# A change to a kernel

A Trainium2 kernel in raw Bass. Each change is traced through the code before it is run; then its result is given, and at the end why.

## The inputs

From the reference program:

~~~python
D_MODEL = 2048
BATCH = 1
SEQ = 256
DEPTH = 2
HEAD_DIM = 128
N_SB_HEADS = D_MODEL // (2 * HEAD_DIM)
N_FOX_HEADS = D_MODEL // (2 * HEAD_DIM)
SB_WIDTH = N_SB_HEADS * HEAD_DIM
FOX_WIDTH = N_FOX_HEADS * HEAD_DIM
IN_WIDTH = 3 * SB_WIDTH + 3 * FOX_WIDTH + N_FOX_HEADS
N_MLA_HEADS = 16
Q_LORA_RANK = 512
KV_LORA_RANK = 512
QK_NOPE_DIM = 128
QK_ROPE_DIM = 64
QK_HEAD_DIM = QK_NOPE_DIM + QK_ROPE_DIM
V_HEAD_DIM = 128
DOWN_WIDTH = Q_LORA_RANK + KV_LORA_RANK + QK_ROPE_DIM
D_FF = 4 * D_MODEL
BLOCK_Q = 128
ROPE_THETA = 10000.0
EPS = 1e-6
FORGET_BIAS_CENTER = 3.0
N_EVEN = (DEPTH + 1) // 2
N_ODD = DEPTH // 2
kernel_name = "hybrid_stickbreak_fox_mla_sqrelu"
_drawn_inputs = setup_inputs
def setup_inputs(seed: int = 0) -> dict:
    key = jax.random.key(seed)
    ks = jax.random.split(key, 24)
    def dense(k, shape, fan_in):
        return jax.random.normal(k, shape, jnp.float32) * (fan_in ** -0.5)
    def gain(k, shape):
        return 1.0 + 0.02 * jax.random.normal(k, shape, jnp.float32)
    x = jax.random.normal(ks[0], (BATCH, SEQ, D_MODEL), jnp.float32)
    offsets = jax.random.randint(ks[1], (BATCH, 1), 0, 2048, dtype=jnp.int32)
    positions = offsets + jnp.arange(SEQ, dtype=jnp.int32)[None, :]
    return {
        "x": x,
        "positions": positions,
        "ln_mix_g": gain(ks[2], (DEPTH, D_MODEL)),
        "ln_mlp_g": gain(ks[3], (DEPTH, D_MODEL)),
        "sf_w_in": dense(ks[4], (N_EVEN, D_MODEL, IN_WIDTH), D_MODEL),
        "sf_b_f": FORGET_BIAS_CENTER + 0.1 * jax.random.normal(ks[5], (N_EVEN, N_FOX_HEADS), jnp.float32),
        "fox_q_g": gain(ks[6], (N_EVEN, HEAD_DIM)),
        "fox_k_g": gain(ks[7], (N_EVEN, HEAD_DIM)),
        "sf_w_o": dense(ks[8], (N_EVEN, SB_WIDTH + FOX_WIDTH, D_MODEL), SB_WIDTH + FOX_WIDTH),
        "mla_w_down": dense(ks[9], (N_ODD, D_MODEL, DOWN_WIDTH), D_MODEL),
        "mla_q_a_g": gain(ks[10], (N_ODD, Q_LORA_RANK)),
        "mla_kv_a_g": gain(ks[11], (N_ODD, KV_LORA_RANK)),
        "mla_w_uq": dense(ks[12], (N_ODD, Q_LORA_RANK, N_MLA_HEADS * QK_HEAD_DIM), Q_LORA_RANK),
        "mla_w_ukv": dense(ks[13], (N_ODD, KV_LORA_RANK, N_MLA_HEADS * (QK_NOPE_DIM + V_HEAD_DIM)), KV_LORA_RANK),
        "mla_q_g": gain(ks[14], (N_ODD, QK_HEAD_DIM)),
        "mla_k_g": gain(ks[15], (N_ODD, QK_HEAD_DIM)),
        "mla_w_o": dense(ks[16], (N_ODD, N_MLA_HEADS * V_HEAD_DIM, D_MODEL), N_MLA_HEADS * V_HEAD_DIM),
        "mlp_w_up": dense(ks[17], (DEPTH, D_MODEL, D_FF), D_MODEL),
        "mlp_w_down": dense(ks[18], (DEPTH, D_FF, D_MODEL), D_FF),
    }
def setup_inputs(seed=0):
    import zlib
    import numpy as np
    out = dict(_drawn_inputs(seed))
    spreads = {}
    factors = {'ln_mix_g': 3.981,
     'sf_b_f': 40.848,
     'fox_q_g': 8.0,
     'fox_k_g': 8.0,
     'mla_q_a_g': 8.0,
     'mla_kv_a_g': 8.0,
     'mla_q_g': 8.0,
     'mla_k_g': 8.0}
    for name, (base, spread) in spreads.items():
        noise = np.random.default_rng([zlib.crc32(name.encode()), seed]).standard_normal(out[name].shape)
        drawn = base * np.exp(spread * noise) if base else spread * noise
        out[name] = __import__('jax').numpy.asarray(drawn.astype(out[name].dtype))
    for name, factor in factors.items():
        out[name] = (out[name] * factor).astype(out[name].dtype)
    return out
~~~

## The kernel

This version passes the check below. Parts that the changes do not touch are left out, as marked.

~~~python
from contextlib import ExitStack
import math
import numpy as np
import concourse.bass as bass
from concourse import mybir
F32 = mybir.dt.float32
F32R = mybir.dt.float32r
I32 = mybir.dt.int32
ALU = mybir.AluOpType
ACT = mybir.ActivationFunctionType
AX_X = mybir.AxisListType.X
P = 128
T = 256
TT = T // P
D = 2048
KT = D // P
HD = 128
NHG = 8
D_FF = 8192
NB = D_FF // D
RANK = 512
NOPE, ROPE = 128, 64
HALF = ROPE // 2
# ... lines 24 to 29 left out
N = 512
AHEAD = 4
# ... lines 32 to 51 stand in the diff
    for c in range(4):
        second.append((f"o{c}", "cols", full("mla_w_o", c * N)))
    return first, second
MIX0, MIX1 = plan_chunks()
FAST_QUADS = 0, 1, 3, 4, 6, 7
PLAIN_QUADS = 2, 5
# ... lines 58 to 74 left out
    first = block_load(layer, b0) + 20 + 2 * l
    return (first, first + 1) if first % SLOTS != SLOTS - 1 else (first + 1, first)
def block_plan(layer, b0):
    load = block_load(layer, b0)
# ... lines 79 to 95 left out
    def put(n, kind, load, half, count=0):
        out[n] = (kind, load, half, kind in ("raw", "b22") and load not in seen, count)
        if kind in ("raw", "b22"):
# ... lines 99 to 109 left out
PIECES = all_pieces()
# ... lines 111 to 114 left out
        for _, kts, _, _, width in loads:
# ... lines 116 to 119 left out
def shape_of(n):
    return SHAPES.get(n, (2, N))
# ... lines 122 to 125 left out
        n += 2 * len(loads)
    return out
# ... lines 128 to 133 stand in the diff
LAST_TURNS = tuple(quad_at(8) + j for j in (3, 5, 7))
LAST_TURN_BANK = 0, 4, 6
GAIN_COL = (0, 32, 16, 48)
# ... lines 137 to 139 left out
def rows_bank(no):
    return 2 * ((no if no < len(ROWS0) else no - len(ROWS0)) % 2)
# ... lines 142 to 145 left out
def plan_steps():
    plan = {}
# ... lines 148 to 162 stand in the diff
    for e in range(4):
        at(min(o + e + 3, o + 5), ("out", 12 + e))
# ... lines 165 to 175 left out
    at(AT0["q2"] + 3, ("cum", 0))
    at(13, ("sines", 0))
# ... lines 178 to 185 stand in the diff
    for g in range(8):
        b = [AT1[f"ukv{g + i}"] if g + i < 8 else AT1["o0"] for i in range(2)]
# ... lines 188 to 207 left out
    for at_, chunks in ((AT0, MIX0), (AT1, MIX1)):
        for name, kind, loads in chunks:
            if name == "q0":
# ... lines 211 to 219 stand in the diff
    plan[AT1["o0"] - 1].sort(key=lambda step: ("turn", "rows", "probs", "squares", "split").index(step[0]))
    for n in [*range(P_MIX0, P_MLP0), *range(P_MIX1, P_MLP1)]:
# ... lines 222 to 229 left out
def steps_after(n):
    return STEPS.get(n, [])
# ... lines 232 to 238 stand in the diff
            return ctx.enter_context(nc.sbuf_tensor(name, shape, dt))
        def sem(name):
            return ctx.enter_context(nc.semaphore(name))
# ... lines 242 to 244 left out
        raw = sb("raw", [P, SLOTS, 4 * N])
        halves = sb("halves", [P, SLOTS, 2, 2 * N], F32R)
        with nc.sbuf_tensor("sd_nat", [P, 4, 2, P], F32R) as sd_nat:
            pass
        nat = sb("nat", [P, 2, TT, N])
        with nc.sbuf_tensor("mix_r", [P, 8192], F32R) as mix_r:
            pass
        mix = sb("mix", [P, 8192])
# ... lines 253 to 258 left out
        ident = sb("ident", [P, P])
# ... lines 260 to 271 left out
        fl = sb("fl", [P, 3, TT, NHG])
# ... lines 273 to 276 left out
        rope_c = sb("rope_c", [P, 2, TT, ROPE])
        rope_s = sb("rope_s", [P, 2, TT, ROPE])
        kpe_ss = sb("kpe_ss", [P, TT])
        st = sb("st", [P, 4, 8])
# ... lines 281 to 283 left out
        r_tok = sb("r_tok", [P, TT])
# ... lines 285 to 290 left out
        v_tok = mix[:, 4096:6144].rearrange("p (b s n) -> p b s n", b=2, s=TT)
# ... lines 292 to 294 left out
        kv_tok = mix[:, 3072:6144].rearrange("p (b s h w n) -> p b s h w n", b=3, s=TT, h=2, w=2)
        q_tok = mix[:, 6144:6912].rearrange("p (s h n) -> p s h n", s=TT, h=2)
        k_tok = mix[:, 6912:7424].rearrange("p (s h n) -> p s h n", s=TT, h=2)
# ... lines 298 to 304 stand in the diff
        cum_i, cum_j = mix_r[:, 7168:7424], mix[:, 7424:7680]
        log_f4 = mix[:, 7680:7936].rearrange("p (s b n) -> p s b n", s=TT, b=4)
        pick = mix[:, 7936:7944]
        kpe = side[:, 0].rearrange("p (s n) -> p s n", s=TT)
        kpe_r = side[:, 1].rearrange("p (s n) -> p s n", s=TT)
        kpe_t = side[:, 2].rearrange("p (s n) -> p s n", s=TT)
# ... lines 311 to 328 left out
        psum = ctx.enter_context(nc.psum_tensor("psum", [P, 8, N], F32))
        SCORES, PROBS, OUT, TURN = psum[:, 4], psum[:, 5], psum[:, 6], psum[:, 7]
# ... lines 331 to 333 left out
        raw_loaded = [sem(f"raw_loaded{i}") for i in range(SLOTS)]
        x_loaded = [sem(f"x_loaded{s}") for s in range(FIRST)]
        first_turned, first_hi, first_split = sem("first_turned"), sem("first_hi"), sem("first_split")
        first_loaded = [sem(f"first_loaded{i}") for i in range(HALVED)]
# ... lines 338 to 343 stand in the diff
        right_read = sem("right_read")
        consts = sem("consts")
# ... lines 346 to 349 left out
        split_done = sem("split_done")
        x_added = sem("x_added")
# ... lines 352 to 358 stand in the diff
        turned, turn_read = sem("turned"), sem("turn_read")
        c_turned, c_hi, c_ready = sem("c_turned"), sem("c_hi"), sem("c_ready")
# ... lines 361 to 374 left out
        joint_copied, combined = sem("joint_copied"), sem("combined")
        half_summed, x_half, out_stored = sem("half_summed"), sem("x_half"), sem("out_stored")
# ... lines 377 to 384 stand in the diff
            kind, load, half, _, _ = PIECES[n]
            if kind == "b22":
                return raw[:, load % SLOTS, half * size + N:(half + 1) * size]
# ... lines 388 to 403 stand in the diff
                     (mla_kv_a_g.rearrange("a (k p) -> (a k) p", p=P), 38, 4),
                     (fox_q_g, 32, 1), (fox_k_g, 33, 1), (mla_q_g[:, 0:NOPE], 42, 1), (mla_k_g[:, 0:NOPE], 43, 1)]
        @block.sync
        def _(sp_):
            def free_slot(load, extra=0):
                if load >= SLOTS:
                    sp_.wait_ge(lo_done, LAST_OF[load - SLOTS] + 1 + extra)
                    if not isinstance(extra, int):
                        sp_.nop()
            def straight(chunks, load):
                for _, _, loads in chunks:
                    for matrix, kts, row, col, width in loads:
                        free_slot(load)
                        dst = raw[:, load % SLOTS, 0:kts * width].rearrange("p (k n) -> p k n", k=kts)
                        src = matrices[matrix][row:row + kts * P, col:col + width].rearrange("(k p) n -> p k n", p=P)
                        if load < HALVED:
                            sp_.dma_start(dst[:, 0:2], src[:, 0:2]).then_inc(first_loaded[load], 16)
# ... lines 421 to 426 stand in the diff
                        if load == HALVED:
                            load_x(FIRST - 1)
                        if load == 4:
                            for src, first, count in gain_rows:
                                sp_.dma_start(gain_in[1][first:first + count], src).then_inc(gains_loaded, 16)
                            sp_.dma_start(pos_i[:], positions[0].rearrange("(s p) -> p s", p=P),
                                          allow_slow_non_contiguous=True).then_inc(pos_loaded, 16)
                            for dst, src in ((rope_g[:, 0, :], mla_q_g[0, NOPE:QKD]),
                                             (rope_g[:, 1, :], mla_k_g[0, NOPE:QKD]), (b_f[:], sf_b_f[0])):
                                sp_.dma_start(dst, src.partition_broadcast(P)).then_inc(vecs_loaded, 16)
            def mlp_block(layer, b0):
                w_up, w_down = mlp_w_up[layer], mlp_w_down[layer]
                load0 = block_load(layer, b0)
                def fetch(load, src):
                    free_slot(load)
                    sp_.dma_start(raw[:, load % SLOTS].rearrange("p (k n) -> p k n", k=4),
                                  src.rearrange("(k p) n -> p k n", p=P)).then_inc(raw_loaded[load % SLOTS], 16)
# ... lines 444 to 480 left out
        def _(pool):
            made = [0]
            def own(ins):
                made[0] += 1
                ins.then_inc(const_step, 1)
                pool.wait_ge(const_step, made[0])
# ... lines 487 to 554 left out
            for g in range(8):
                pool.wait_ge(rows_read, ROWS1[f"uq{g}"] + 1)
# ... lines 557 to 581 left out
        def _(act):
            own_steps = [0]
            def own(ins):
                own_steps[0] += 1
                ins.then_inc(act_step, 1)
                act.wait_ge(act_step, own_steps[0])
            def split_hi(n):
                kind, load, half, first, count = PIECES[n]
                if load < HALVED and kind == "raw":
# ... lines 591 to 596 stand in the diff
                    act.wait_ge(pieces_used, n - SLOTS + 1)
                nc.scalar.copy(half_piece(n, 0), raw_piece(n)).then_inc(hi_done, 1)
            powers = [0]
            def power(m):
# ... lines 601 to 603 left out
                nc.scalar.activation(st[:, 2, 0:m], st[:, 3, 0:m], ACT.Exp, scale=-0.5).then_inc(rows_ln, 1)
            act.dma_start(gain_in[0], ln_mix_g.rearrange("l (k p) -> (l k) p", p=P)).then_inc(gain0_loaded, 16)
            act.preload_act_table_set("natural_log_exp_and_others")
            def square_x(tt):
# ... lines 608 to 644 left out
            def evict(dst, src, scale=None):
                if scale is None:
                    return nc.scalar.copy(dst, src)
                return nc.scalar.activation(dst, src, ACT.Copy, scale=scale)
            def square_rows(pairs):
                for src, junk, total, scale in pairs:
# ... lines 651 to 678 stand in the diff
            def late_squares(no):
                act.wait_ge(rows_read, no + 1)
                square_rows([(q_tok[:, tt, e], sq_tok[:, 2 * tt + e], st[:, 0, 2 * tt + e:1 + 2 * tt + e], None)
                             for tt in range(TT) for e in range(2)])
                power(8)
            def wide_rows(name, last_piece, no):
# ... lines 685 to 693 stand in the diff
                elif name[:2] == "uq":
                    if int(name[2]):
                        act.wait_ge(turned, 16 + 3 * int(name[2]))
                    if name != "uq7":
                        square_rows([(banks[tt][:, e * QKD:(e + 1) * QKD], sq_tok[:, 2 * tt + e],
                                      st[:, 0, 2 * tt + e:1 + 2 * tt + e], None) for tt in range(TT) for e in range(2)])
                elif name in ("q2", "k2", "q3", "k3"):
                    square_rows([(banks[tt][:, e * HD:(e + 1) * HD], mix[:, 6144 + (4 * tt + e) * HD:6144 + (4 * tt + e + 1) * HD],
                                  st[:, 0, 4 * tt + e:4 * tt + e + 1], r_tok[:, tt:tt + 1]) for tt in range(TT) for e in range(4)])
                for tt in range(TT):
# ... lines 704 to 715 stand in the diff
                        ins = evict(q_tok[:, tt].rearrange("p h n -> p (h n)"), banks[tt][:, 0:2 * QKD])
                return ins
            def cum():
                act.wait_ge(cum_done, 1)
                nc.scalar.copy(cum_i, TURN[:, 0:T]).then_inc(cum_hi, 1)
            def turn(t):
                if t < 16:
                    act.wait_ge(turned, t + 1)
                    g, what, half = t // 4, (t % 4) // 2, t % 2
                    dst = (qT, kT)[what][:, g % 2, 2 * half:2 * half + 2]
                    scale = ((SB_SCALE, None), (q_gain[:, 0:1], gains[:, 65:66]))[g // 2][what]
                    evict(dst, TURN.rearrange("p (h t) -> p h t", h=2), scale).then_inc(turn_read, 1)
            def turn_c(n):
                act.wait_ge(c_turned, n + 1)
                for i in range(2):
                    k = 2 * n + i
                    col = (70 if n < 2 else 66) + k % 4
# ... lines 733 to 735 left out
            def scores(n):
# ... lines 737 to 742 left out
                else:
                    act.wait_ge(max_ready, n - NHG + 1)
# ... lines 745 to 748 left out
            def probs(n):
# ... lines 750 to 753 left out
                else:
                    act.wait_ge(probs_turned, n + 1)
                    nc.scalar.copy(w_t(b), PROBS[:, 0:3 * P]).then_inc(probs_t, 1)
            def head_out(n):
                act.wait_ge(out_done, n + 1)
                if not out_on_pool(n):
                    nc.scalar.copy(a[:, n % KT, 0], head_bank(n)[:, 0:T]).then_inc(out_hi, 1)
                else:
                    if n >= 18:
                        act.wait_ge(out_ready, n - 1)
                    nc.scalar.copy(o_buf[:, n % 2], head_bank(n)[:, 0:T]).then_inc(out_copied, 1)
            def right_half(set_, end):
                act.wait_ge(pieces_used, end)
                nc.scalar.copy(s_buf, psum[:, 4 * set_:4 * set_ + 4, T:2 * T]).then_inc(right_read, 1)
            def mixer(chunks, start, rows_no, norm):
                n = start
                for name, kind, loads in chunks:
                    for j in range(2 * len(loads)):
                        for what, arg in steps_after(n):
# ... lines 773 to 776 left out
                            elif what == "turn_x":
                                if arg == 3:
                                    turned_x(norm - 1, 3, DOWN_BANK[3])
                                else:
                                    turned_x(norm, arg, out_bank(arg))
                            elif what == "rows":
# ... lines 783 to 790 stand in the diff
                                square_x(arg)
                            elif what == "first_x":
                                first_x(arg)
# ... lines 794 to 807 left out
            def token_sums_hi(no, i):
                act.wait_ge(a_step, 24 * no + 4 * i + 4)
                nc.scalar.copy(sd_of(i)[:, :, 0], a_sum).then_inc(sd_hi, 1)
            def mlp_block(layer, b0):
                base, no = block_base(layer, b0), block_no(layer, b0)
                for c in range(4):
# ... lines 814 to 822 left out
                    nc.scalar.copy(a[:, 4 * c:4 * c + 4, 0, :], y_buf).then_inc(y_hi, 1)
# ... lines 824 to 844 left out
        def _(dve):
            own_steps = [0]
            def own(ins):
                own_steps[0] += 1
                ins.then_inc(dve_step, 1)
                dve.wait_ge(dve_step, own_steps[0])
# ... lines 851 to 930 left out
            def first_r():
# ... lines 932 to 934 left out
                v.tensor_tensor(r_tok[:], st[:, 3, 0:TT], st[:, 2, 0:TT], ALU.mult).then_inc(r_ready, 1)
            def cum():
# ... lines 937 to 940 left out
                v.tensor_tensor(cum_i[rows_of[1]], TURN[rows_of[1], 0:T], cum_i[rows_of[1]].bitcast(F32), ALU.subtract)
                v.tensor_scalar(cum_j[rows_of[2]], cum_i[rows_of[2]].bitcast(F32), -1.0, None, ALU.mult)
                own(v.tensor_tensor(cum_j[rows_of[3]], cum_i[rows_of[3]].bitcast(F32), TURN[rows_of[3], 0:T], ALU.subtract))
# ... lines 944 to 950 stand in the diff
                    dve.wait_ge(logf_in, 1)
                    dve.wait_ge(logf_ln, 1)
# ... lines 953 to 958 left out
                elif name in ("q2", "k2", "q3", "k3"):
                    w = nat[:, "qk".index(name[0])].rearrange("p s (h n) -> p (s h) n", n=HD)
                    dve.wait_ge(squared, 1 + ("q2", "k2", "q3", "k3").index(name))
                    power(8, 1.0 / HD)
                    dve.wait_ge(rows_read, no + 1)
                    own(v.tensor_tensor(st[:, 3], st[:, 3], st[:, 2], ALU.mult))
                    v.tensor_tensor(w, w, st[:, 3].unsqueeze(2).broadcast_to([P, 8, HD]), ALU.mult)\
# ... lines 966 to 974 stand in the diff
                    v.tensor_tensor(w, w, st[:, 3, 0:TT].unsqueeze(2).broadcast_to([P, TT, N]), ALU.mult)\
# ... lines 976 to 993 stand in the diff
                    power(8, 1.0 / QKD)
                    v.tensor_tensor(st[:, 3], st[:, 3], st[:, 2], ALU.mult).then_inc(rk_ready, 1)
                    dve.wait_ge(rk_ready, g + 1)
                    dve.wait_ge(rows_read, no + 1)
# ... lines 998 to 1003 left out
            def norm_rows():
# ... lines 1005 to 1007 left out
                v.tensor_tensor(r_tok[:], st[:, 3, 0:TT], st[:, 2, 0:TT], ALU.mult).then_inc(r_ready, 1)
            def turn(t):
                dve.wait_ge(turned, t + 1)
                g, what = (t - 16) // 3, (t - 16) % 3
                src = TURN.rearrange("p (h t) -> p h t", h=2)
# ... lines 1013 to 1068 left out
            def mixer(chunks, start, rows_no, norm):
                n = start
                for name, kind, loads in chunks:
                    for j in range(2 * len(loads)):
                        fill = any(what == "scores" for what, _ in steps_after(n))
                        if kind == "cols" and j == 2 * len(loads) - 1:
                            c = int(name[1])
                            dve.wait_ge(pieces_used, n + 1)
# ... lines 1077 to 1083 left out
                        for what, arg in steps:
# ... lines 1085 to 1110 left out
                            elif what == "norm_rows":
                                norm_rows()
# ... lines 1113 to 1119 stand in the diff
                dve.wait_ge(sq_done, 4 + 8 * layer)
                own(v.tensor_reduce(st[:, 0, 0:TT], ss_c[:], AX_X, ALU.add))
                own(v.tensor_scalar(st[:, 1, 0:TT], st[:, 0, 0:TT], 1.0 / D, EPS, ALU.mult, ALU.add))
                own(v.reciprocal(r2_tok[:], st[:, 1, 0:TT]))
            def weight_sums(layer, b0, m):
                q = FAST_QUADS[m]
                one, _ = pair_loads(layer, b0, q // 2)
                dve.wait_ge(raw_loaded[one % SLOTS], 16 * (one // SLOTS + 1))
# ... lines 1128 to 1131 left out
                v.tensor_tensor(t[:, 0], b11, u[:, 1], ALU.add).then_inc(t_step, 1)
                dve.wait_ge(t_step, stepped_count(layer, b0, m) - 1)
                v.tensor_tensor(t[:, 1], b21, t[:, 0], ALU.add).then_inc(t_step, 1)
# ... lines 1135 to 1257 left out
        def _(pe):
            mm = nc.tensor.matmul
            def piece_rows(n, kt0, total_kts, bank0, src):
                kts, width = shape_of(n)
                hi = half_piece(n, 0).rearrange("p (k n) -> p k n", k=kts)
                lo = half_piece(n, 1).rearrange("p (k n) -> p k n", k=kts)
                for i in range(kts):
                    k = kt0 + i
                    for tt in range(TT):
                        bank = psum[:, bank0 + tt, 0:width]
                        x_hi = src(k, 0)[:, tt * P:(tt + 1) * P]
                        x_lo = src(k, 1)[:, tt * P:(tt + 1) * P]
                        mm(bank, x_hi, hi[:, i], start=(k == 0), stop=False)
                        mm(bank, x_hi, lo[:, i], start=False, stop=False)
                        last = mm(bank, x_lo, hi[:, i], start=False, stop=(k == total_kts - 1))
                return last
            def last_piece(n, kt0, bank0, src):
                hi = half_piece(n, 0).rearrange("p (k n) -> p k n", k=2)
                lo = half_piece(n, 1).rearrange("p (k n) -> p k n", k=2)
                for tt in range(TT):
                    for i in range(2):
# ... lines 1279 to 1281 left out
                        last = mm(psum[:, bank0 + tt], x_lo, hi[:, i], start=False, stop=(i == 1))
                    if tt == 0:
                        last.then_inc(half_summed, 1)
                return last
            def first_piece(bank0):
# ... lines 1287 to 1297 left out
                pe.wait_ge(lo_done, 1)
                for k in range(2):
# ... lines 1300 to 1323 stand in the diff
                    for group in COL_GROUPS:
                        for which in ((0, 1) if k == 0 else (1, 0)):
                            for m in group:
                                bank = psum[:, 4 * set_ + m]
                                cols = slice(i * N + m * P, i * N + (m + 1) * P)
                                if which == 0:
                                    last = mm(bank, half_piece(n, 0)[:, cols], src[:, k].rearrange("p s t -> p (s t)"),
                                              start=(k == 0), stop=(k == KT - 1))
                                else:
                                    last = mm(bank[:, T:2 * T], half_piece(n, 1)[:, cols], src[:, k, 0],
# ... lines 1334 to 1341 left out
            nc.tensor.transpose(psum[:, 7, 0:32], gain_in[0], ident[0:32, 0:32]).then_inc(gains_turned, 1)
            def turn_x(c, bank):
# ... lines 1344 to 1409 left out
            def scores(n):
# ... lines 1411 to 1426 left out
                if n < 16:
# ... lines 1428 to 1432 left out
                    mm(second, cum_i[:, P:T], minus_cum, start=False, stop=True).then_inc(scores_done, 1)
                else:
# ... lines 1435 to 1437 left out
                    mm(second, qr[:, P:T], kr, start=False, stop=True).then_inc(scores_done, 1)
# ... lines 1439 to 1455 left out
            def head_out(n):
# ... lines 1457 to 1465 left out
                elif held:
# ... lines 1467 to 1473 stand in the diff
                    vs = [kv_tok[:, g % 3, tt, e, 1] for tt in range(TT)]
                mm(head_bank(n)[:, 0:T], vs[0], w_t(b)[:, 0:2 * P], start=True, stop=False)
                mm(head_bank(n)[:, P:T], vs[1], w_t(b)[:, 2 * P:3 * P], start=False, stop=True).then_inc(out_done, 1)
            def mixer(chunks, start, rows_no, splits0, heads0, norm):
                n = start
                for name, kind, loads in chunks:
                    count = 2 * len(loads)
                    latent = name[:2] in ("uk", "uq")
                    total = 4 if latent else KT
                    if kind != "cols":
# ... lines 1484 to 1490 stand in the diff
                        if c < 2:
                            pe.wait_ge(rows_read, (len(ROWS0) if heads0 == 0 else len(ROWS0) + len(ROWS1)) - 1 + c)
                        else:
                            pe.wait_ge(split_done, splits0 + 4 + c - 1)
                    for j in range(count):
                        kts, _ = shape_of(n)
                        if n == 0:
                            first_piece(rows_bank(no)).then_inc(pieces_used, 1)
# ... lines 1499 to 1502 left out
                        if kind == "cols":
                            if c == 0:
                                pe.wait_ge(out_ready, heads0 + 2 * j + 2)
                            last = piece_rows(n, j * kts, total, out_bank(c), lambda k, s: a[:, k, s])
                        elif latent:
                            src = 0 if name[:3] == "ukv" else 4
                            pe.wait_ge(c_ready, 2 if src == 0 else 4)
                            last = piece_rows(n, j * kts, total, rows_bank(no), lambda k, s, src=src: latent_tile(src + k)[:, s])
                        else:
                            if norm == 1:
# ... lines 1513 to 1522 stand in the diff
                                if arg == 3:
                                    pe.wait_ge(x_added, NORM_ADDED[norm - 1] + 4)
                                    turn_x(3, DOWN_BANK[3])
                                else:
                                    pe.wait_ge(x_added, NORM_ADDED[norm] + arg + 1)
                                    turn_x(arg, out_bank(arg))
                            elif what == "first_x":
# ... lines 1530 to 1537 stand in the diff
                                {"turn": turn, "turn_c": turn_c, "scores": scores, "probs": probs,
                                 "out": head_out}[what](arg)
# ... lines 1540 to 1547 left out
            def fast_quad(n, q, added):
                first, last = q == FAST_QUADS[0], q == FAST_QUADS[-1]
                of = sd_of(FAST_QUADS.index(q))
                s1, s2, s3, s4 = (tuple(of[:, i, s] for s in range(2)) for i in range(4))
                for i, parts in enumerate((((X1, tokens(2 * q, 0), 0), (X2, tokens(2 * q + 1, 0), 1)),
# ... lines 1553 to 1560 left out
                    ins.then_inc(pieces_used, 1)
            def plain_quad(n, q):
                first, last = q == PLAIN_QUADS[0], q == PLAIN_QUADS[-1]
                for i, banks in enumerate(((X2, X4), (X3, X8))):
# ... lines 1565 to 1569 left out
                    ins.then_inc(pieces_used, 1)
# ... lines 1571 to 1629 left out
def kernel(**inputs):
# ... lines 1631 to 1636 left out
    for name in _INS:
        arr = _np.ascontiguousarray(inputs[name])
        arrays[f"in_{name}"] = arr
        args.append(nc.dram_tensor(f"in_{name}", arr.shape, _mybir.dt.from_np(arr.dtype), kind="ExternalInput").ap())
# ... lines 1641 to 1644 left out
~~~

## The check

Each version is built for the chip and then run in the instruction-level simulator with its race detector on. The run must end, and the outputs must be finite and agree with the reference within bounds. A version can fail by a data race, a semaphore race, a deadlock, NaN or inf, wrong values, a read of memory that it has not written, or a refusal by the build. The simulator fills memory that was never written with NaN and refuses most reads of bytes that still belong to an earlier tile.

## Change 1, to the kernel above

~~~diff
--- before.py
+++ after.py
@@ -32,20 +32,24 @@
 SLOTS = 4
 COL_GROUPS = ((0, 1), (2, 3))
 GROUPS = 4
+CKV = (RANK + ROPE) // 2
 def plan_chunks():
     def full(matrix, col, width=N, k_tiles=KT):
         return [(matrix, 4, 4 * P * l, col, width) for l in range(k_tiles // 4)]
     first = []
     for g in range(GROUPS):
-        if g == 2:
-            first.append(("f", "narrow", [("w_in", KT, 0, 6 * NHG * HD, NHG)]))
         for j, what in enumerate("qkv"):
-            first.append((f"{what}{g}", "rows", full("w_in", (3 * (g // 2) + j) * NHG * HD + (g % 2) * N)))
+            col = (3 * (g // 2) + j) * NHG * HD + (g % 2) * N
+            if what == "v" and g == 1:
+                first.append(("v1a", "rows", full("w_in", col, N // 2)))
+                first.append(("v1b", "rows", full("w_in_f", col + N // 2, N // 2 + NHG)))
+            else:
+                first.append((f"{what}{g}", "rows", full("w_in", col)))
     for c in range(4):
         first.append((f"o{c}", "cols", full("w_o", c * N)))
-    second = [("ckv", "rows", full("w_down", RANK)),
-              ("cq", "rows", full("w_down", 0)),
-              ("kpe", "narrow", [("w_down", KT, 0, 2 * RANK, ROPE)])]
+    second = [("ckva", "rows", full("w_down", RANK, CKV)),
+              ("ckvb", "rows", full("w_down", RANK + CKV, CKV)),
+              ("cq", "rows", full("w_down", 0))]
     for g in range(8):
         second.append((f"ukv{g}", "rows", full("w_ukv", g * N, N, 4)))
         second.append((f"uq{g}", "rows", full("w_uq", g * 2 * QKD, 2 * QKD, 4)))
@@ -128,6 +132,7 @@
 AT0, AT1 = chunk_starts(MIX0, P_MIX0), chunk_starts(MIX1, P_MIX1)
 ROWS0 = {c[0]: n for n, c in enumerate(x for x in MIX0 if x[1] != "cols")}
 ROWS1 = {c[0]: n + len(ROWS0) for n, c in enumerate(x for x in MIX1 if x[1] != "cols")}
+LATENT = {"ckva": (0, 0, CKV), "ckvb": (0, CKV, RANK - CKV), "cq": (1, 0, RANK)}
 UP0, UP1 = 0, 4 * NB
 ADDED_WO0, ADDED_MLP0, ADDED_WO1, ADDED_MLP1 = 0, 4, 4 + 4 * NB, 8 + 4 * NB
 DOWN_BANK = (4, 6, 0, 2)
@@ -148,15 +153,15 @@
     def at(n, *steps):
         plan.setdefault(n, []).extend(steps)
     base = [AT0[f"q{g}"] for g in range(GROUPS)]
+    def in_group(g, p):
+        return base[g] + (p if g != 1 or p < 16 else 16 + 2 * (p - 16))
     for g in range(GROUPS):
         for e in range(4 if g else 0):
             h = 4 * (g - 1) + e
             for what, j in (("scores", 0), ("probs", 2), ("out", 4)):
-                at(base[g] + 6 * e + j, (what, h))
-        at(base[g] + 12, ("turn", 4 * g))
-        at(base[g] + 14, ("turn", 4 * g + 1))
-        at(base[g] + 20, ("turn", 4 * g + 2))
-        at(base[g] + 22, ("turn", 4 * g + 3))
+                at(in_group(g, 6 * e + j), (what, h))
+        for t, p in enumerate((12, 14, 20, 22)):
+            at(in_group(g, p), ("turn", 4 * g + t))
     o = AT0["o0"]
     for e in range(4):
         at(o + e + 2, ("probs", 12 + e))
@@ -178,8 +183,8 @@
     for o in (AT0["o0"], AT1["o0"]):
         for c in range(3):
             at(o + 8 * (c + 1) + 2, ("turn_x", c))
-    at(AT1["ckv"] + 2, ("turn_x", 3))
-    at(AT1["ckv"] + 4, ("norm_rows", 0))
+    at(AT1["ckva"] + 2, ("turn_x", 3))
+    at(AT1["ckva"] + 5, ("norm_rows", 0))
     at(AT1["cq"] + 3, ("turn_c", 0))
     at(AT1["cq"] + 5, ("turn_c", 1))
     at(AT1["ukv0"], ("turn_c", 2), ("turn_c", 3))
@@ -211,9 +216,6 @@
                 pass
             elif kind == "rows":
                 at(at_[name] + 2 * len(loads) - 1, ("rows", name))
-            elif kind == "narrow":
-                at(at_[name] + 1, ("narrow", name))
-                at(at_[name] + 2, ("rows", name))
     at(AT1["o0"] - 1, ("squares", "uq7"))
     for n in (AT0["o0"] - 1, AT0["o0"] + 5, AT1["o0"] - 1, AT1["o0"] + 5):
         at(n, ("split", 0))
@@ -232,7 +234,7 @@
 def build(nc, x, positions, ln_mix_g, ln_mlp_g, sf_w_in, sf_b_f, fox_q_g, fox_k_g, sf_w_o,
           mla_w_down, mla_q_a_g, mla_kv_a_g, mla_w_uq, mla_w_ukv, mla_q_g, mla_k_g, mla_w_o,
           mlp_w_up, mlp_w_down, out):
-    matrices = {"w_in": sf_w_in[0], "w_o": sf_w_o[0], "w_down": mla_w_down[0], "w_ukv": mla_w_ukv[0],
+    matrices = {"w_in": sf_w_in[0], "w_in_f": sf_w_in[0], "w_o": sf_w_o[0], "w_down": mla_w_down[0], "w_ukv": mla_w_ukv[0],
                 "w_uq": mla_w_uq[0], "mla_w_o": mla_w_o[0]}
     with ExitStack() as ctx:
         def sb(name, shape, dt=F32):
@@ -298,7 +300,6 @@
         q_rot = mix[:, 7424:7936].rearrange("p (w s h n) -> p w s h n", w=2, s=TT, h=2)
         k_rot = mix[:, 7936:8192].rearrange("p (s h n) -> p s h n", s=TT, h=2)
         o_buf = nat[:, 1, :, T:2 * T]
-        narrow_t = nat[:, 0, 0]
         sq_tok = nat[:, 0].rearrange("p s n -> p (s n)")[:, 0:4 * QKD].rearrange("p (m n) -> p m n", m=4)
         gain_in = nat[0:32, 0, 0, 0:P], nat[0:44, 0, 1, 0:P]
         sd = mix_r[:, 0:4096].rearrange("p (q i s t) -> p q i s t", q=4, i=4, s=2)
@@ -338,6 +339,7 @@
         gain0_loaded = sem("gain0_loaded")
         pos_loaded, gains_loaded, vecs_loaded = sem("pos_loaded"), sem("gains_loaded"), sem("vecs_loaded")
         hi_done, lo_done = sem("hi_done"), sem("lo_done")
+        f_loaded = [sem(f"f_loaded{i}") for i in range(SLOTS)]
         pieces_used = sem("pieces_used")
         r_ready = sem("r_ready")
         rows_read, cols_read = sem("rows_read"), sem("cols_read")
@@ -352,7 +354,6 @@
         sq_done = sem("sq_done")
         rows_stat, rows_ln = sem("rows_stat"), sem("rows_ln")
         squared = sem("squared")
-        narrow_out, narrow_done = sem("narrow_out"), sem("narrow_done")
         normed = sem("normed")
         trig_args, trig_done, rope_ready = sem("trig_args"), sem("trig_done"), sem("rope_ready")
         logf_in, logf_abs, logf_ln, logf_ready = sem("logf_in"), sem("logf_abs"), sem("logf_ln"), sem("logf_ready")
@@ -377,8 +378,6 @@
         block = ctx.enter_context(nc.Block())
         def flat(kts, width):
             return kts * width
-        def narrow(n):
-            return shape_of(n)[1] in (NHG, ROPE)
         def raw_piece(n):
             kts, width = shape_of(n)
             size = flat(kts, width)
@@ -388,16 +387,9 @@
             if kind[0] == "t":
                 pair = u_sum[U_BUFFER[load]] if kind == "t13" else v_sum[load % 2]
                 return pair.rearrange("p i n -> p (i n)")
-            piece = raw[:, load % SLOTS, half * size:(half + 1) * size]
-            return piece.rearrange("p (k n) -> p k n", k=kts) if narrow(n) else piece
-        def narrow_piece(n):
-            kts, width = shape_of(n)
-            return halves[:, n % SLOTS].rearrange("p w n -> p (w n)")[:, 0:2 * kts * width]\
-                .rearrange("p (k w n) -> p k w n", k=kts, w=2)
+            return raw[:, load % SLOTS, half * size:(half + 1) * size]
         def half_piece(n, which):
             kts, width = shape_of(n)
-            if narrow(n):
-                return narrow_piece(n)[:, :, which]
             return halves[:, n % SLOTS, which, 0:N if PIECES[n][0] == "b22" else flat(kts, width)]
         gain_rows = [(ln_mlp_g.rearrange("l (k p) -> (l k) p", p=P), 0, 32),
                      (mla_q_a_g.rearrange("a (k p) -> (a k) p", p=P), 34, 4),
@@ -421,6 +413,11 @@
                             load_x(2 * load + 1)
                             sp_.dma_start(dst[:, 2:4], src[:, 2:4]).then_inc(raw_loaded[load], 16)
                             load_x(2 * load + 2)
+                        elif matrix == "w_in_f":
+                            sp_.dma_start(dst[:, :, 0:N // 2], src[:, :, 0:N // 2]).then_inc(raw_loaded[load % SLOTS], 16)
+                            gates = matrices[matrix][row:row + kts * P, 6 * NHG * HD:]
+                            sp_.dma_start(dst[:, :, N // 2:width], gates.rearrange("(k p) n -> p k n", p=P))\
+                               .then_inc(f_loaded[load % SLOTS], 16)
                         else:
                             sp_.dma_start(dst, src).then_inc(raw_loaded[load % SLOTS], 16)
                         load += 1
@@ -591,6 +588,8 @@
                     act.wait_ge((raw_loaded if half else first_loaded)[load], 16)
                 elif first:
                     act.wait_ge(raw_loaded[load % SLOTS], 16 * (load // SLOTS + 1))
+                    if AT0["v1b"] <= n < AT0["q2"]:
+                        act.wait_ge(f_loaded[load % SLOTS], 16)
                 elif count:
                     act.wait_ge(u_summed[load % 2] if kind == "t13" else t_step, count)
                 if n >= SLOTS:
@@ -651,28 +650,16 @@
                     ins = nc.scalar.activation(junk, src, ACT.Square, accum_out=total,
                                                **({} if scale is None else {"scale": scale}))
                 ins.then_inc(squared, 1)
-            def narrow_copy(name, last_piece, no):
-                act.wait_ge(pieces_used, last_piece + 1)
-                width = shape_of(last_piece)[1]
-                nc.scalar.copy(narrow_t[0:2 * width], psum[0:2 * width, rows_bank(no)]).then_inc(narrow_out, 1)
             def rows(name, last_piece, no):
-                if name in ("f", "kpe"):
-                    act.wait_ge(narrow_done, 1 + (name == "kpe"))
-                    act.wait_ge(r_ready, 1 + (name == "kpe"))
-                    for tt in range(TT):
-                        dst, width = (fl[:, 0, tt], NHG) if name == "f" else (kpe[:, tt], ROPE)
-                        ins = evict(dst, psum[:, rows_bank(no) + 1, tt * width:(tt + 1) * width], r_tok[:, tt:tt + 1])
-                else:
-                    ins = wide_rows(name, last_piece, no)
-                ins.then_inc(rows_read, 1)
-                if name == "f":
+                wide_rows(name, last_piece, no).then_inc(rows_read, 1)
+                if name == "v1b":
                     act.wait_ge(logf_in, 1)
                     own(nc.scalar.activation(fl[:, 2], fl[:, 1], ACT.Abs))
                     own(nc.scalar.activation(fl[:, 0], fl[:, 2], ACT.Exp, scale=-1.0))
                     nc.scalar.activation(fl[:, 2], fl[:, 0], ACT.Ln, bias=1.0).then_inc(logf_ln, 1)
                 if name in ("q2", "k2", "q3", "k3"):
                     power(8)
-                elif name in ("ckv", "cq"):
+                elif name in ("ckvb", "cq"):
                     power(TT)
                 elif name[:2] == "uq" and name != "uq7":
                     power(8)
@@ -685,9 +672,11 @@
                 act.wait_ge(pieces_used, last_piece + 1)
                 act.wait_ge(r_ready, 1 + (no >= len(ROWS0)))
                 banks = [psum[:, rows_bank(no) + tt] for tt in range(TT)]
-                if name in ("ckv", "cq"):
-                    square_rows([(banks[tt], mix[:, 7168 + tt * N:7168 + (tt + 1) * N], st[:, 0, tt:tt + 1],
-                                  r_tok[:, tt:tt + 1]) for tt in range(TT)])
+                if name in LATENT:
+                    cols = LATENT[name][2]
+                    part = TT if name == "ckvb" else 0
+                    square_rows([(banks[tt][:, 0:cols], mix[:, 7168 + tt * N:7168 + tt * N + cols],
+                                  st[:, 0, part + tt:part + tt + 1], r_tok[:, tt:tt + 1]) for tt in range(TT)])
                 elif name[:3] == "ukv":
                     square_rows([(banks[tt][:, 2 * e * HD:2 * e * HD + NOPE], nat[:, 1, tt, e * NOPE:(e + 1) * NOPE],
                                   st[:, 0, 4 + 2 * tt + e:5 + 2 * tt + e], None) for tt in range(TT) for e in range(2)])
@@ -704,12 +693,18 @@
                     r = r_tok[:, tt:tt + 1]
                     if name[0] in "qk":
                         ins = evict(nat[:, "qk".index(name[0]), tt], banks[tt], r)
+                    elif name in ("v1a", "v1b"):
+                        half = name == "v1b"
+                        ins = evict(v_tok[:, 1, tt, half * N // 2:(half + 1) * N // 2], banks[tt][:, 0:N // 2], r)
+                        if half:
+                            ins = evict(fl[:, 0, tt], banks[tt][:, N // 2:N // 2 + NHG], r)
                     elif name[0] == "v":
                         ins = evict(v_tok[:, int(name[1]) % 2, tt], banks[tt], r)
-                    elif name == "ckv":
-                        ins = evict(nat[:, 0, tt], banks[tt], r)
-                    elif name == "cq":
-                        ins = evict(nat[:, 1, tt], banks[tt], r)
+                    elif name in LATENT:
+                        which, col, cols = LATENT[name]
+                        ins = evict(nat[:, which, tt, col:col + cols], banks[tt][:, 0:cols], r)
+                        if name == "ckvb":
+                            ins = evict(kpe[:, tt], banks[tt][:, cols:cols + ROPE], r)
                     elif name[:3] == "ukv":
                         ins = evict(kv_tok[:, int(name[3]) % 3, tt].rearrange("p h w n -> p (h w n)"), banks[tt])
                     else:
@@ -783,8 +778,6 @@
                                 rows(arg, n, rows_no[arg])
                             elif what == "squares":
                                 late_squares(rows_no[arg])
-                            elif what == "narrow":
-                                narrow_copy(arg, n, rows_no[arg])
                             elif what == "first_r":
                                 power(TT)
                             elif what == "square_x":
@@ -944,7 +937,7 @@
                 v.tensor_scalar(cum_i[64:P], cum_j[64:P], 0.0, 1.0, ALU.mult, ALU.add).then_inc(cum_ready, 1)
             normed_no = [0]
             def rows(name, no):
-                if name == "f":
+                if name == "v1b":
                     dve.wait_ge(rows_read, no + 1)
                     bias = b_f[:].unsqueeze(1).broadcast_to([P, TT, NHG])
                     v.tensor_tensor(fl[:, 1], fl[:, 0], bias, ALU.add).then_inc(logf_in, 1)
@@ -966,9 +959,11 @@
                      .then_inc(normed, 1)
                     normed_no[0] += 1
                     dve.wait_ge(normed, normed_no[0])
-                elif name in ("ckv", "cq"):
-                    w = nat[:, ("ckv", "cq").index(name)]
-                    dve.wait_ge(squared, 5 + (name == "cq"))
+                elif name in ("ckvb", "cq"):
+                    w = nat[:, ("ckvb", "cq").index(name)]
+                    dve.wait_ge(squared, 6 + (name == "cq"))
+                    if name == "ckvb":
+                        own(v.tensor_tensor(st[:, 0, 0:TT], st[:, 0, 0:TT], st[:, 0, TT:2 * TT], ALU.add))
                     power(TT, 1.0 / RANK)
                     own(v.tensor_tensor(st[:, 3, 0:TT], st[:, 3, 0:TT], st[:, 2, 0:TT], ALU.mult))
                     dve.wait_ge(rows_read, no + 1)
@@ -976,18 +971,17 @@
                      .then_inc(normed, 1)
                     normed_no[0] += 1
                     dve.wait_ge(normed, normed_no[0])
-                elif name == "kpe":
-                    dve.wait_ge(rows_read, no + 1)
-                    own(v.tensor_tensor(kpe_t, kpe, kpe, ALU.mult))
-                    own(v.tensor_reduce(kpe_ss[:], kpe_t, AX_X, ALU.add))
-                    v.tensor_tensor(kpe_r, kpe, rope_c[:, 1], ALU.mult)
-                    v.tensor_tensor(kpe_t[:, :, 0:HALF], kpe[:, :, HALF:ROPE], rope_s[:, 1, :, 0:HALF], ALU.mult)
-                    own(v.tensor_tensor(kpe_t[:, :, HALF:ROPE], kpe[:, :, 0:HALF], rope_s[:, 1, :, HALF:ROPE], ALU.mult))
-                    own(v.tensor_tensor(kpe_r, kpe_r, kpe_t, ALU.add))
+                    if name == "ckvb":
+                        own(v.tensor_tensor(kpe_t, kpe, kpe, ALU.mult))
+                        own(v.tensor_reduce(kpe_ss[:], kpe_t, AX_X, ALU.add))
+                        v.tensor_tensor(kpe_r, kpe, rope_c[:, 1], ALU.mult)
+                        v.tensor_tensor(kpe_t[:, :, 0:HALF], kpe[:, :, HALF:ROPE], rope_s[:, 1, :, 0:HALF], ALU.mult)
+                        own(v.tensor_tensor(kpe_t[:, :, HALF:ROPE], kpe[:, :, 0:HALF], rope_s[:, 1, :, HALF:ROPE], ALU.mult))
+                        own(v.tensor_tensor(kpe_r, kpe_r, kpe_t, ALU.add))
                 elif name[:2] == "uq":
                     g = int(name[2])
                     q = q_tok.rearrange("p s h n -> p (s h) n")
-                    dve.wait_ge(squared, 6 + 2 * g + 2)
+                    dve.wait_ge(squared, 7 + 2 * g + 2)
                     own(v.tensor_tensor(st[:, 0, 4:8].rearrange("p (s h) -> p s h", s=TT),
                                         st[:, 0, 4:8].rearrange("p (s h) -> p s h", s=TT),
                                         kpe_ss[:].unsqueeze(2).broadcast_to([P, TT, 2]), ALU.add))
@@ -1113,7 +1107,7 @@
                             elif what == "turn":
                                 if arg >= 16:
                                     turn(arg)
-                            elif what not in ("narrow", "square_x", "squares"):
+                            elif what not in ("square_x", "squares"):
                                 {"turn_c": turn_c, "probs": probs, "out": head_out}[what](arg)
                         n += 1
             def inverse_square(layer):
@@ -1300,24 +1294,6 @@
                     for tt in range(TT):
                         last = mm(psum[:, bank0 + tt], h[:, k, 0, tt * P:(tt + 1) * P], lo[:, k], start=False, stop=False)
                 return last
-            def piece_narrow(n, kt0, no):
-                for i in range(shape_of(n)[0]):
-                    k = kt0 + i
-                    w = narrow_piece(n)[:, i].rearrange("p w n -> p (w n)")
-                    last = mm(psum[0:w.shape[1], rows_bank(no)], w, h[:, k].rearrange("p s t -> p (s t)"),
-                              start=(k == 0), stop=(k == KT - 1))
-                return last
-            def narrow_back(name, no):
-                width = NHG if name == "f" else ROPE
-                pe.wait_ge(narrow_out, 1 + (name == "kpe"))
-                terms = [(s, w) for s in range(2) for w in range(2)]
-                for tt in range(TT):
-                    for s, w in terms:
-                        ins = mm(psum[:, rows_bank(no) + 1, tt * width:(tt + 1) * width],
-                                 narrow_t[0:2 * width, s * T + tt * P:s * T + (tt + 1) * P],
-                                 ident[0:2 * width, w * width:(w + 1) * width],
-                                 start=((s, w) == terms[0]), stop=((s, w) == terms[-1]))
-                ins.then_inc(narrow_done, 1)
             def piece_cols(n, j, set_, src):
                 for i in range(2):
                     k = 2 * j + i
@@ -1467,7 +1443,7 @@
                     pe.wait_ge(out_ready, held)
                 if n < 16:
                     g, e = n // 4, n % 4
-                    pe.wait_ge(rows_read, ROWS0[f"v{g}"] + 1)
+                    pe.wait_ge(rows_read, ROWS0["v1b" if g == 1 else f"v{g}"] + 1)
                     vs = [v_tok[:, g % 2, tt, e * HD:(e + 1) * HD] for tt in range(TT)]
                 else:
                     g, e = (n - 16) // 2, n % 2
@@ -1484,7 +1460,7 @@
                         no = rows_no[name]
                         if no >= 2:
                             pe.wait_ge(rows_read, no - 1)
-                        if name == "ckv":
+                        if name == "ckva":
                             pe.wait_ge(split_done, splits0 + 1)
                     else:
                         c = int(name[1])
@@ -1513,10 +1489,7 @@
                                 pe.wait_ge(first_split, min(FIRST, kts * (j + 1) // 2))
                             else:
                                 pe.wait_ge(split_done, splits0 + min(4, (kts * (j + 1) + 3) // 4))
-                            if kind == "rows":
-                                last = piece_rows(n, j * kts, total, rows_bank(no), lambda k, s: h[:, k, s])
-                            else:
-                                last = piece_narrow(n, j * kts, no)
+                            last = piece_rows(n, j * kts, total, rows_bank(no), lambda k, s: h[:, k, s])
                         last.then_inc(pieces_used, 1)
                         for what, arg in steps_after(n):
                             if what == "turn_x":
@@ -1530,8 +1503,6 @@
                                 first_x(arg)
                             elif what == "gains":
                                 other_gains()
-                            elif what == "rows" and arg in ("f", "kpe"):
-                                narrow_back(arg, rows_no[arg])
                             elif what == "cum":
                                 cum()
                             elif what in ("turn", "turn_c", "scores", "probs", "out"):
~~~

### Trace

1. The hunks in order.
 - `plan_chunks`: `f` goes and v1 becomes v1a (256 wide) and v1b (264 wide). ckv becomes ckva and ckvb (CKV = 288 each), and `kpe` goes.
 - `LATENT` is new. `in_group` stretches the group 1 plan steps.
 - `norm_rows` moves to ckva+5, `turn_x` 3 to ckva+2. The narrow steps go.
 - `w_in_f` aliases `w_in`. `narrow_t`, `narrow_piece`, `narrow_out` and `narrow_done` go. Four `f_loaded` semaphores come.
 - Sync: two DMAs per v1b load. ACT: an extra wait in `split_hi`; new evictions into `v_tok`, `fl`, `nat`, `kpe`; sums in `st[:, 0, 2:4]`.
 - DVE: an add of the two partial sums, the kpe work under ckvb, new `squared` counts.
 - PE: narrow matmuls removed, waits renamed.

2. Source columns. v1b has col = 2·1024 + 512 = 2560, then + 256 = 2816. The main DMA takes 2816..3071, the last 256 columns of v1. The gates start at 6·8·128 = 6144, and IN_WIDTH is 6152, so `6 * NHG * HD:` gives exactly 8 columns for `dst[:, :, 256:264]`. The unused tail of `src` (to 3080) is in bounds. ckvb starts at 512 + 288 = 800 and ends at 1088 = DOWN_WIDTH. Its first 224 columns finish ckv (to 1024) and the last 64 are the rope key.

3. Do the pieces fit? A raw load of 4 × 288 = 1152 is below 4N = 2048. A half of 2 × 288 = 576 is below the 1024 of `halves`. With width 264 a half is 528, and `raw[:, slot, half*size:(half+1)*size]` gives 0..527 and 528..1055, matching `dst` laid out as k × 264. PSUM takes 264 or 288 fp32 of a 512-column bank, within the Trainium skill's PSUM rule that one matmul output stays in one bank.

4. Load counters. Loads before v1a: five chunks × 4 = 20. v1a is 20..23, v1b is 24..27, in slots 0..3. Each `f_loaded[slot]` gets one 16. ACT waits `f_loaded[load % SLOTS] >= 16` for first readers with `AT0["v1b"] <= n < AT0["q2"]`. `raw_loaded` still gets one 16 per load: load 24 needs 16·7 = 112, from loads 0,4,...,24. Two DMAs in flight with separate semaphores cannot fill each other's count. `free_slot(load)` runs before both. The DMA page of the Trainium skill makes the full 16 the proof of landing, and each wait asks for that.

5. Is the second piece of a v1b load covered? It has `first` false, but ACT has already waited for both semaphores at the first piece on its own stream. The DVE low split of these bytes is in left-out lines; `raw_piece` and `hi_done` on the printed side need ACT to have read the piece. No printed line lets a reader in early.

6. Banks and row numbers. ROWS0: q0 0, k0 1, v0 2, q1 3, k1 4, v1a 5, v1b 6, q2 7. The old f was 6, so q2 onward keeps its numbers, total 13. ROWS1: ckva 13, ckvb 14, cq 15, ukv0 16, where before ckv 13, cq 14, kpe 15. `rows_bank` gives ckva banks 0/1, ckvb 2/3, cq 0/1, ukv0 2/3. PE waits `rows_read >= no - 1`: for cq 14, which is ckva's eviction. Each row step increments `rows_read` once, so the counts hold.

7. Can `turn_x(3)` into bank 2 at ckva+2 collide with ckvb in banks 2/3? ckva's last pieces have j = 6, 7 with kts 2: min(4, (16+3)//4) = 4, so PE waits for `splits0 + 4` before ckvb starts. The four splits include chunk 3, which is what is turned there. The suspicion closes on `split_done, splits0 + min(4, ...)`.

8. Group 1 timeline. It has 32 pieces: q1 0..7, k1 8..15, v1a 16..23, v1b 24..31. `in_group`: 16→16, 18→20, 20→24, 22→28. Head 3 scores at 20, probs 24, out 28; turns at 12, 14, 24, 28. rows of k1 come at 15, ahead of both k turns. On equal positions 12 and 14, scores or probs are appended before the turn as before. At 24, probs 3 precedes turn 6; at 28, out 3 precedes turn 7. Order is preserved and all steps precede group 2, which starts at 32. Heads 4..7 wait `ROWS0["v1b"] + 1` = 7, which covers both v1 halves.

9. Evictions on ACT. With `half` True, `half * N // 2` is 256 and `(half + 1) * N // 2` is 512; False gives 0 and 256. `v_tok[:, 1]` is filled with no gap. The gates go from columns 256..263 to `fl[:, 0, tt]`. The last instruction returned is the fl copy of tt = 1 and carries `rows_read`. The Trainium skill calls the ScalarE queue strict FIFO, so the increment follows the earlier copies. Dispatch order: "v1a" misses `"qk"`, hits the new branch before `name[0] == "v"`. ckvb writes `nat[:, 0, tt, 288:512]` and `kpe` from 224..287.

10. Does v1b deadlock on the forget gate? ACT increments `rows_read` to 7, then waits `logf_in`. DVE, at the same step, waits 7 and increments `logf_in`, then waits `logf_ln`, which ACT gives. `cum` stays at q2+3, after it. The loop closes. `b_f` was loaded around load 4; the wait on it is left out, and the row moves by one piece only.

11. `squared` count: q2,k2,q3,k3 = 4, ckva 5, ckvb 6, cq 7, ukv0 8, uq0 9. DVE waits 6 for ckvb, 7 for cq, and 7 + 2g + 2 = 9 at uq0, 23 at uq7. All match. ckva increments without a `power`, and both engines skip it: ACT tests `("ckvb", "cq")`, DVE the same tuple.

12. Partial sums. ckva writes `st[:, 0, 0:2]`, ckvb `st[:, 0, 2:4]`. Could `norm_rows`, at ckva+5, still be reading `st` when ckva's squares land at +7? `wide_rows` waits `r_ready >= 2`, given by the last `norm_rows` instruction. DVE adds 2:4 into 0:2 through `own`, then `power(TT, 1/RANK)` reads it. Could cq's squares overwrite column 0 early? ACT's own `power(TT)` for ckvb takes the statistics DVE hands over through `rows_stat` before it produces `rows_ln`, ahead of cq on the same queue; the wait itself is among left-out lines. 288 + 224 = 512 = RANK, so the mean is right.

13. The junk of ckva is 7168..7455 and 7680..7967, inside the region the old ckv used at the same moment. kpe_r, kpe_t and kpe_ss are now produced one chunk earlier, before their first use at uq0. Whether another user of `side` or the writer of `rope_c[:, 1]` lies between ckvb and cq is in left-out lines. `("sines", 0)` at step 13 is in the first mixer, well before.

14. `normed`: four, then ckvb 5, cq 6, unchanged in number. `turn_c` 0 and 1 at cq+3 and cq+5 follow ckvb's rows; 2 and 3 at ukv0 follow cq's.

15. MLP alignment. The first mixer goes from 65 to 68 loads (52 + 16), the second from 41 to 44 (12 + 16 + 16). `pair_loads` tests `first % SLOTS`; 68 + 20 = 88 gives slots 0,1 and then 2,3, so pairs are adjacent without the swap. Plans are computed from lists on the printed lines; the rest is left out.

16. Removed waits: `narrow_out` and `narrow_done` go with both their increments and their waits. Semaphores grow by two, four added and two dropped.

17. Weighing: no printed count, slice or bank disagrees. The riskiest new access is the gate column DMA into the raw slot, closed by `act.wait_ge(f_loaded[load % SLOTS], 16)`. What remains open is the earlier use of `side` and the shifted load numbers in unseen lines. The forecast is a pass.

Verdict before the run: it passes the check (chance of passing: 82 in 100).

### Result

The version passed the check. It also gave the right result on a Trainium2 chip.

## Why change 1 passed

A near version failed with a semaphore race:

~~~text
SemaphoreRace: Activation (I-1562) waits for semaphore $124 f_loaded >= 16, which can be met by SP (I-120) (incremented it to 16) and also by SP (I-126) (incremented it to 48): on hardware the wait may pass after either.
~~~

From that version to this one:

~~~diff
--- before.py
+++ after.py
@@ -340,5 +340,5 @@
         pos_loaded, gains_loaded, vecs_loaded = sem("pos_loaded"), sem("gains_loaded"), sem("vecs_loaded")
         hi_done, lo_done = sem("hi_done"), sem("lo_done")
-        f_loaded = sem("f_loaded")
+        f_loaded = [sem(f"f_loaded{i}") for i in range(SLOTS)]
         pieces_used = sem("pieces_used")
         r_ready = sem("r_ready")
@@ -418,5 +418,5 @@
                             gates = matrices[matrix][row:row + kts * P, 6 * NHG * HD:]
                             sp_.dma_start(dst[:, :, N // 2:width], gates.rearrange("(k p) n -> p k n", p=P))\
-                               .then_inc(f_loaded, 16)
+                               .then_inc(f_loaded[load % SLOTS], 16)
                         else:
                             sp_.dma_start(dst, src).then_inc(raw_loaded[load % SLOTS], 16)
@@ -590,5 +590,5 @@
                     act.wait_ge(raw_loaded[load % SLOTS], 16 * (load // SLOTS + 1))
                     if AT0["v1b"] <= n < AT0["q2"]:
-                        act.wait_ge(f_loaded, 16 * (load - AT0["v1b"] // 2 + 1))
+                        act.wait_ge(f_loaded[load % SLOTS], 16)
                 elif count:
                     act.wait_ge(u_summed[load % 2] if kind == "t13" else t_step, count)
~~~

It holds most narrowly at the gate columns. The v1b loads 24 to 27 each issue a main DMA and a gate DMA, and all four can be in flight at once because they fill four slots. The gate DMA ends in `.then_inc(f_loaded[load % SLOTS], 16)`, and ACT waits `act.wait_ge(f_loaded[load % SLOTS], 16)`. Each of the four semaphores gets exactly one increment of 16, so only the DMA of that slot can meet the wait.

The near version counted all four on one `f_loaded`, with the wait `16 * (load - AT0["v1b"] // 2 + 1)`. v1b starts at piece 48, so this is 16, 32, 48, 64. The message says the wait for 16 can be met by SP I-120 (to 16) and by SP I-126 (to 48). That is likely the first load's wait, met by the gate DMA of the first or the third load. ACT's `raw_loaded` wait covers the other DMA of the load and says nothing of the gate columns.

The rule comes from the message, and the Trainium skill's DMA page agrees: completion is not FIFO per issuing engine, and two DMAs in flight that are waited for one by one need one semaphore per in-flight slot. The chip run gave the right result for this version. The near version on a chip: not run.

The trace in hindsight. The forecast was right. Step 4 decided it: one 16 per slot on `f_loaded`, with separate semaphores for DMAs in flight. Step 17 names the same line.

Step 10 says "the row moves by one piece only". That holds only relative to q2. The f rows stood at piece 48 + 2 = 50, the v1b rows stand at 48 + 7 = 55, five pieces later. Nothing follows from it, as `cum` stays at q2 + 3.

These counts recompute: rows 13 to 16, `squared` 5 to 9 and 23, loads 68 and 44.

Steps 5, 10, 12, 13 and 15 leaned on left-out lines: the low split, the `b_f` wait, the `rows_stat` wait, the users of `side`, `block_load`. The pass settles these for the simulator, and the chip result showed no harm.

To carry over. When a change splits a load into two DMAs and several such loads are in flight together, check that the added DMA has its own semaphore per slot, or that each increment a wait does not count is ordered after that wait or after the increments it counts.
